# A change to a kernel

A Trainium2 kernel in raw Bass. Each change is traced through the code before it is run; then its result is given, and at the end why.

## The inputs

From the reference program:

~~~python
D_MODEL = 1024
BATCH = 1
SEQ = 512
DEPTH = 2
DEC_BATCH = 1
DEC_SEQ = 32
PAST_LEN = 256
CHUNK = 64
N_A_LAYERS = DEPTH // 2
N_B_LAYERS = DEPTH - N_A_LAYERS
CONV_CH = D_MODEL
CONV_WIDTH = 31
N_HEADS = 16
QK_NOPE = 64
QK_ROPE = 32
V_HEAD = 64
KV_LORA = 256
Q_LORA = 512
ROPE_THETA = 10000.0
QBLOCK = 128
NORM_EPS = 1e-6
ATTN_SCALE = 1.0 / math.sqrt(QK_NOPE + QK_ROPE)
kernel_name = 'yoco_conformer_conv_mla_stream_step'
_drawn_inputs = setup_inputs
def setup_inputs(seed: int = 0) -> dict:
    key = jax.random.key(seed)
    ks = jax.random.split(key, 24)
    f32 = jnp.float32
    nrm = lambda k, shape, fan: jax.random.normal(k, shape, f32) * (fan ** -0.5)
    gain = lambda k, shape: 1.0 + 0.05 * jax.random.normal(k, shape, f32)
    small = lambda k, shape: 0.02 * jax.random.normal(k, shape, f32)
    return {
        'x_prompt': jax.random.normal(ks[0], (BATCH, SEQ, D_MODEL), f32),
        'x_sample': jax.random.normal(ks[1], (DEC_BATCH, DEC_SEQ, D_MODEL), f32),
        'state_conv': jax.random.normal(ks[2], (N_A_LAYERS, DEC_BATCH, CONV_WIDTH - 1, CONV_CH), f32),
        'cache_kv_latent': jax.random.normal(ks[3], (DEC_BATCH, PAST_LEN, KV_LORA), f32),
        'cache_k_rope': jax.random.normal(ks[4], (DEC_BATCH, PAST_LEN, QK_ROPE), f32),
        'g_pre': gain(ks[5], (DEPTH, D_MODEL)),
        'g_post': gain(ks[6], (DEPTH, D_MODEL)),
        'w_a_in': nrm(ks[7], (N_A_LAYERS, D_MODEL, 3 * CONV_CH), D_MODEL),
        'w_a_dw': nrm(ks[8], (N_A_LAYERS, CONV_WIDTH, CONV_CH), CONV_WIDTH),
        'b_a_dw': small(ks[9], (N_A_LAYERS, CONV_CH)),
        'g_a_ln': gain(ks[10], (N_A_LAYERS, CONV_CH)),
        'b_a_ln': small(ks[11], (N_A_LAYERS, CONV_CH)),
        'w_a_out': nrm(ks[12], (N_A_LAYERS, CONV_CH, D_MODEL), CONV_CH),
        'g_kv_in': gain(ks[13], (D_MODEL,)),
        'w_kv_a': nrm(ks[14], (D_MODEL, KV_LORA + QK_ROPE), D_MODEL),
        'g_kv_a': gain(ks[15], (KV_LORA,)),
        'w_kv_b': nrm(ks[16], (KV_LORA, N_HEADS * (QK_NOPE + V_HEAD)), KV_LORA),
        'w_b_in': nrm(ks[17], (N_B_LAYERS, D_MODEL, Q_LORA + N_HEADS * V_HEAD), D_MODEL),
        'g_q_a': gain(ks[18], (N_B_LAYERS, Q_LORA)),
        'w_q_b': nrm(ks[19], (N_B_LAYERS, Q_LORA, N_HEADS * (QK_NOPE + QK_ROPE)), Q_LORA),
        'w_b_out': nrm(ks[20], (N_B_LAYERS, N_HEADS * V_HEAD, D_MODEL), N_HEADS * V_HEAD),
    }
def setup_inputs(seed=0):
    import zlib
    import numpy as np
    out = dict(_drawn_inputs(seed))
    spreads = {}
    factors = {}
    for name, (base, spread) in spreads.items():
        noise = np.random.default_rng([zlib.crc32(name.encode()), seed]).standard_normal(out[name].shape)
        drawn = base * np.exp(spread * noise) if base else spread * noise
        out[name] = __import__('jax').numpy.asarray(drawn.astype(out[name].dtype))
    for name, factor in factors.items():
        out[name] = (out[name] * factor).astype(out[name].dtype)
    return out
~~~

## The kernel

This version passes the check below. Parts that the changes do not touch are left out, as marked.

~~~python
from contextlib import ExitStack
import concourse.bass as bass
from concourse import mybir
F32 = mybir.dt.float32
F32R = mybir.dt.float32r
BF16 = mybir.dt.bfloat16
ALU = mybir.AluOpType
ACT = mybir.ActivationFunctionType
AX_X = mybir.AxisListType.X
P = 128
D = 1024
KD = D // P
SEQ, DEC, PAST = 512, 32, 256
T = SEQ + DEC
HB = T // 2
NB = 2
# ... lines 17 to 22 left out
NG = HEADS // GH
# ... lines 24 to 26 left out
HIST = WIDTH - 1
VCOLS = HIST + SEQ + HIST + DEC
CCOLS = VCOLS - HIST
# ... lines 30 to 39 left out
LAST_DVE_TAPS, PE_TAPS = 10, 13
# ... lines 41 to 52 left out
U_G = U_Z + 2 * KD
GU = KQ + KL
U_BO = U_G + NG * GU
# ... lines 56 to 72 left out
N_IN, N_LN, N_O, N_H, N_KV, N_Q, N_F = 0, 2, (4, 6), (5, 7), 8, 9, 10
# ... lines 74 to 96 left out
         24: (24,), 25: (25,), 28: (26,), 29: (27,), 30: (28,), 31: (29,), 33: (30,), 34: (31,)}
O_EARLY = KD // 2
O_EARLY_DONE = (NG - 1) * NS
O_EARLY_AT = {30: (0, 1), 31: (2, 3)}
# ... lines 101 to 106 stand in the diff
def final_count(tiles, b, m):
    return len(tiles[0]) * b + tiles[b].index(m) + 1
def evacs(eng, n):
    return sum(GTASKS[t % NTASK][3] == eng for t in range(n + 1))
# ... lines 111 to 123 left out
V_BDW = V_DW + 8 * WIDTH
# ... lines 125 to 128 left out
def unit_cols(u):
# ... lines 130 to 133 left out
    if U_G <= u < U_BO and (u - U_G) % GU < KQ:
# ... lines 135 to 142 left out
def build(nc, x_t, state_t, ckv_t, ckr_t, w_in, w_ao, w_kv, w_bi, w_qb, w_kb, w_bo, vecs_d, cc_d, ss_d, krs_d,
          y_out, conv_out, c_out, kr_out):
    ctx = ExitStack()
    with ctx:
# ... lines 147 to 150 left out
        def region(side, *specs):
            st = ExitStack()
            return st, [st.enter_context(nc.sbuf_tensor(n, s, d, side=side)) for n, s, d in specs]
        xT = keep("xT", [P, KD, T])
        zs = keep("zs", [P, KD, T])
# ... lines 156 to 162 left out
        ones = keep("ones", [P, P])
        warm = keep("warm", [1, 1])
        mean_b = keep("mean_b", [P, T])
        rstd_b = keep("rstd_b", [P, T])
# ... lines 167 to 171 left out
        sq = keep("sq", [P, 4, HB], F32, "right")
        left, (act_hi, act_lo, rtop_hi, rtop_lo) = region(
            "left", ("act_hi", [P, KD, T], F32R), ("act_lo", [P, KD, T], F32R),
            ("rtop_hi", [P, 8, 512], F32R), ("rtop_lo", [P, 8, 512], F32R))
        right, (y, v, sig, prod, part, ysums, state) = region(
            "right", ("y", [P, KD, T], F32), ("v", [P, 2, VCOLS], F32), ("sig", [P, T], F32),
            ("prod", [P, PRODS, CCOLS], F32), ("part", [P, 2, CCOLS], F32),
            ("ysums", [P, 2, T], F32), ("state", [P, KD, HIST], F32))
        right.close()
        qn_hi = keep("qn_hi", [P, KQ, T], F32R, "right")
        qn_lo = keep("qn_lo", [P, KQ, T], F32R, "right")
        c_hi = keep("c_hi", [P, KL, KEYS], F32R, "right")
        c_lo = keep("c_lo", [P, KL, KEYS], F32R, "right")
        right, (qa, cf, kr_ps) = region("right", ("qa", [P, KQ, T], F32), ("cf", [P, KL, KEYS], F32),
                                        ("kr_ps", [2 * ROPE, HB], F32))
        right.close()
        left.close()
        left, (kT, probs, qT, vt, ident) = region(
            "left", ("kT", [P, 2 * GH, KEYS], F32), ("probs", [P, 2, 2, 512], F32),
            ("qT", [P, 2 * GH, T], F32), ("vt", [P, 2 * KT, GH * VH], F32),
            ("ident", [P, P], F32))
        right, (pT, rope_a, rope_r) = region(
# ... lines 194 to 200 stand in the diff
            ("o_lo", [P, KD, T], F32R), ("btop_lo", [P, 8, 512], F32R))
        left.close()
        diags = [cc[:, P * i:P * i + P] for i in range(4)] + [kr[:, P * i:P * i + P] for i in range(6)] + [
            ss[:, P * i:P * i + P] for i in range(3)]
        eye = mean_b[:, 0:P]
        ps = ctx.enter_context(nc.psum_tensor("ps", [P, 8, 512], F32))
# ... lines 207 to 212 left out
        conv_out_done, rope_moved, krows_in, outs_done = (
            sem("conv_out_done"), sem("rope_moved"), sem("krows_in"), sem("outs_done"))
        hi_done = sem("hi_done")
# ... lines 216 to 225 left out
        oe_hi, oe_lo = sem("oe_hi"), sem("oe_lo")
        oo_hi, f_evac, fsq_done = sem("oo_hi"), sem("f_evac"), sem("fsq_done")
# ... lines 228 to 234 left out
        osum_done, hsum_done, qsum_done, fsum_done = sem("osum_done"), sem("hsum_done"), sem("qsum_done"), sem("fsum_done")
# ... lines 236 to 238 left out
        oo_lo, y_done = sem("oo_lo"), sem("y_done")
        pool_self, y_done_pool = sem("pool_self"), sem("y_done_pool")
        mask_set = sem("mask_set")
        pool_set, lo_done, v_done, padd_done = sem("pool_set"), sem("lo_done"), sem("v_done"), sem("padd_done")
        yz_lo, xn_lo, c_lo_done, qn_lo_done = sem("yz_lo"), sem("xn_lo"), sem("c_lo_done"), sem("qn_lo_done")
        xstat_done, mt_done, ystat_done, ymean_done, o_done, ostat_done, hstat_done = (
            sem("xstat_done"), sem("mt_done"), sem("ystat_done"), sem("ymean_done"), sem("o_done"), sem("ostat_done"), sem("hstat_done"))
        ptap_done = sem("ptap_done")
        p_done, pstat_done, g_done = sem("p_done"), sem("pstat_done"), sem("g_done")
        scores_done, pt_done, pv_done, f_done, fstat_done = (
# ... lines 249 to 254 stand in the diff
            return flat[:, 1024 * q + 512 - HB:1024 * q + 512 + HB]
        def half_of(q, b):
            return ps[:, 2 * q + b, 512 - HB:512] if b == 0 else ps[:, 2 * q + b, 0:HB]
        def silu_out(n):
            b, k = divmod(n, KD)
            return ps[:, SILU_BANKS[b][k % 2], 0:HB]
        def two(ap):
            return ap.rearrange("p (b t) -> p b t", b=NB)
        def slot(u):
            n = unit_cols(u)
            if u >= U_G:
                m = u - U_G
                if m < NG * GU + KD:
                    return rlow_hi[:, m % 8, 0:n], rlow_lo[:, m % 8, 0:n]
                return btop_hi[:, m % 8, 0:n], btop_lo[:, m % 8, 0:n]
            s = u % RING
            if s < 8:
                return rlow_hi[:, s, 0:n], rlow_lo[:, s, 0:n]
            return rtop_hi[:, s - 8, 0:n], rtop_lo[:, s - 8, 0:n]
        def wait_slot(act, u):
# ... lines 275 to 288 left out
            elif u < U_BO + KD:
# ... lines 290 to 304 left out
        def scale_unit(dve, u):
# ... lines 306 to 308 left out
            nc.vector.tensor_scalar(raw, raw, vecs[:, gain:gain + 1], None, ALU.mult).then_inc(scaled, 1)
        def hi(act, u):
# ... lines 311 to 314 left out
            nc.scalar.activation(slot(u)[0], stage[:, u % STAGES, 0:unit_cols(u)], ACT.Copy).then_inc(hi_done, 1)
# ... lines 316 to 322 left out
        def mm3(out, w, xh, xl, start, stop):
            wh, wl = w
            nc.tensor.matmul(out, wh, xh, start=start, stop=False)
            nc.tensor.matmul(out, wh, xl, start=False, stop=False)
            return nc.tensor.matmul(out, wl, xh, start=False, stop=stop)
        def cols(w, c, n=P):
            return w[0][:, c:c + n], w[1][:, c:c + n]
        block = ctx.enter_context(nc.Block())
        @block.sync
        def _(sp):
            def load(u):
                if u >= STAGES:
                    sp.wait_ge(lo_done, u - STAGES + 1)
                sp.dma_start(stage[:, u % STAGES, 0:unit_cols(u)], unit_src(u)).then_inc(stage_in[u % STAGES], 16)
            for i in range(4):
                b, k = i // 2, KD // 2 * (i % 2)
                sp.dma_start(xT[:, k:k + KD // 2, blk(b)], x_t[:, k:k + KD // 2, blk(b)]).then_inc(x_in[i], 16)
# ... lines 340 to 342 left out
            sp.dma_start(vecs[:], vecs_d).then_inc(vecs_in, 16)
            for u in range(2, 8):
                load(u)
            sp.dma_start(state[:], state_t).then_inc(state_in, 16)
            for j in range(KD):
                for u in range(8 * (j + 1), 8 * (j + 2)):
                    load(u)
                sp.wait_ge(v_done, j + 1)
                sp.dma_start(conv_out[:, j, 0:HIST], v[:, j % 2, SEQ:SEQ + HIST]).then_inc(conv_out_done, 16)
                sp.dma_start(conv_out[:, j, HIST:2 * HIST], v[:, j % 2, VCOLS - HIST:VCOLS]).then_inc(conv_out_done, 16)
            for u in range(U_AO + KD, U_KV):
                load(u)
            sp.wait_ge(ptap_done, 1)
            sp.dma_start(cc[:], cc_d).then_inc(tables_in, 16)
            sp.dma_start(ss[:], ss_d).then_inc(tables_in, 16)
            sp.dma_start(kr[ROPE:2 * ROPE, 0:T], krs_d).then_inc(tables_in, 16)
            sp.dma_start(kr[2 * ROPE:3 * ROPE, T:KEYS], ckr_t).then_inc(cache_in, 16)
            for u in range(U_KV, U_KV + 4):
                load(u)
            sp.wait_ge(yz_lo, 2 * KD)
            sp.dma_start(cf[:, :, T:KEYS], ckv_t).then_inc(cache_in, 16)
            for u in range(U_KV + 4, U_G + GU):
                load(u)
            sp.wait_ge(c_full, KL)
            sp.dma_start(c_out, cf[:, :, 0:T]).then_inc(c_stored, 16)
            sp.wait_ge(kr_done, 2)
            sp.dma_start(kr_out, kr[2 * ROPE:3 * ROPE, 0:T]).then_inc(outs_done, 16)
            for u in range(U_G + GU, U_G + 2 * GU):
                load(u)
            sp.wait_ge(p_done, len(TASKS3))
            sp.wait_ge(mask_set, 6)
            for h in range(2 * GH):
                sp.dma_start(kT[2 * ROPE:QK, h, :], kr[2 * ROPE:QK, :]).then_inc(krows_in, 16)
                sp.dma_start(qT[3 * ROPE:QK, h, :], kr[0:MROWS, 0:T]).then_inc(krows_in, 16)
            for g in range(NG):
                sp.wait_ge(rope_done, 2 * (g + 1))
                for i in range(GH):
                    h = GH * (g % 2) + i
                    for half in range(2):
                        sp.dma_start(qT[NOPE + 16 * half:NOPE + 16 * half + 16, h, :],
                                     rope_r[64 * half + 16 * i:64 * half + 16 * i + 16, g % 2, :]).then_inc(rope_moved, 16)
                if g:
                    first = U_G + GU * (g + 1)
                    for u in range(first, first + GU if g + 1 < NG else UNITS):
                        load(u)
            for n in range(2 * KD):
                b, i = divmod(n, KD)
                m = Y_ORDER[b][i]
                if m in FINAL_DVE[b]:
# ... lines 392 to 398 stand in the diff
        @block.scalar
        def _(act):
            def load_table(func):
                nc.scalar.activation(warm[:], ones[0:1, 0:1], func)
            act.wait_ge(const_set, 1)
            load_table(ACT.Sqrt)
            def xsquare(n):
                b, i = divmod(n, KD // 2)
# ... lines 407 to 413 stand in the diff
                xsquare(n)
            hi(act, 0)
            hi(act, 1)
            xsquare(4)
# ... lines 418 to 423 left out
            for n in range(2 * KD):
                b, k = divmod(n, KD)
                act.wait_ge(u_full, n + 1)
                nc.scalar.activation(act_hi[:, k, blk(b)], ps[:, 6 + n % 2, 0:HB], ACT.Copy).then_inc(uhi_done, 1)
# ... lines 428 to 434 left out
            def ysquare(j):
# ... lines 436 to 438 left out
                nc.scalar.activation(sq[:, 2 * (j % 2):2 * (j % 2) + 2, :], two(y[:, j, :]), ACT.Square).then_inc(ysq_done, 1)
            def tap_product(j, i):
# ... lines 441 to 446 left out
                nc.scalar.activation(prod[:, i % PRODS, :], v[:, j % 2, w:w + CCOLS], ACT.Copy,
                                     scale=vecs[:, V_DW + WIDTH * j + w:V_DW + WIDTH * j + w + 1]).then_inc(prod_done, 1)
            def evac_z(j):
                act.wait_ge(mt_done, 3 * j + 3)
                nc.scalar.activation(zs[:, j, :], joined((3 * j + 2) % 2), ACT.Copy).then_inc(z_evac, 1)
            def gate_silu(j):
                nc.scalar.activation(zs[:, j, :], zs[:, j, :], ACT.Silu).then_inc(gate_done, 1)
            act.wait_ge(state_in, 16)
            for j in range(KD + 1):
# ... lines 456 to 470 left out
                if j < KD:
                    if j >= 2:
                        act.wait_ge(y_ready, j - 1)
                    nc.scalar.activation(v[:, j % 2, HIST + SEQ:2 * HIST + SEQ], state[:, j, :], ACT.Copy).then_inc(state_put, 1)
# ... lines 475 to 498 left out
                if j == KD - 3:
                    act.wait_ge(pool_set, 2)
                    for i in range(PE_TAPS):
                        col = V_DW + WIDTH * (KD - 1) + LAST_DVE_TAPS + i
                        nc.scalar.activation(diags[i], eye, ACT.Copy, scale=vecs[:, col:col + 1]).then_inc(diag_done, 1)
# ... lines 504 to 512 left out
            for b in range(NB):
                nc.scalar.activation(sq[:, 2 + b, :], y[:, KD - 1, blk(b)], ACT.Square).then_inc(ysq_done, 1)
            def mean_square(b):
                act.wait_ge(ymean_done, b + 1)
                nc.scalar.activation(rstd_b[:, blk(b)], ps[:, YMEAN[b], 0:HB], ACT.Square, scale=1.0 / D).then_inc(msq_done, 1)
# ... lines 518 to 521 left out
            def evac_o(n):
                b, m = divmod(n, KD)
                act.wait_ge(o_done, n + 1)
                nc.scalar.activation(y[:, m, blk(b)], ps[:, n % 4, 0:HB], ACT.Square).then_inc(osq_done, 1)
                nc.scalar.activation(zs[:, m, blk(b)], ps[:, n % 4, 0:HB], ACT.Copy).then_inc(o_evac, 1)
            def split_yz(n):
                b, k = divmod(n, KD)
                act.wait_ge(yz_full, n + 1)
                nc.scalar.activation(act_hi[:, k, blk(b)], y[:, k, blk(b)], ACT.Copy).then_inc(yz_hi, 1)
# ... lines 531 to 555 left out
            def hsquare(n):
                b, m = divmod(n, KD)
                act.wait_ge(h_done, n + 1)
                nc.scalar.activation(y[:, m, blk(b)], xT[:, m, blk(b)], ACT.Square).then_inc(hsq_done, 1)
            def xn_split(n):
                b, m = divmod(n, KD)
                act.wait_ge(xn_full, n + 1)
                nc.scalar.activation(act_hi[:, m, blk(b)], zs[:, m, blk(b)], ACT.Copy).then_inc(xn_hi, 1)
            def evac_p(p):
# ... lines 565 to 567 left out
                if kind == "z":
                    nc.scalar.activation(zs[:, m, blk(b)], src, ACT.Silu).then_inc(p_evac, 1)
                elif kind == "q":
                    nc.scalar.activation(y[:, KL + m, blk(b)], src, ACT.Square).then_inc(psq_done, 1)
                    nc.scalar.activation(qa[:, m, blk(b)], src, ACT.Copy).then_inc(p_evac, 1)
                elif m < KL:
                    nc.scalar.activation(y[:, m, blk(b)], src, ACT.Square).then_inc(psq_done, 1)
                    nc.scalar.activation(cf[:, m, blk(b)], src, ACT.Copy).then_inc(p_evac, 1)
                else:
                    if b:
                        act.wait_ge(kr_done, 1)
                    nc.scalar.activation(kr_ps[:], ps[0:2 * ROPE, p % 4, 0:HB], ACT.Copy).then_inc(p_evac, 1)
# ... lines 580 to 623 left out
            for k in range(KL):
                nc.scalar.activation(c_hi[:, k, T:KEYS], cf[:, k, T:KEYS], ACT.Copy).then_inc(c_hi_done, 1)
# ... lines 626 to 633 left out
            for p in range(ZTASK, len(TASKS3)):
# ... lines 635 to 641 left out
                if C_AT <= i < C_AT + KL:
                    k = i - C_AT
                    act.wait_ge(c_full, k + 1)
                    nc.scalar.activation(c_hi[:, k, 0:T], cf[:, k, 0:T], ACT.Copy).then_inc(c_hi_done, 1)
                if Q_AT <= i < Q_AT + KQ:
                    k = i - Q_AT
                    act.wait_ge(qn_full, k + 1)
                    nc.scalar.activation(qn_hi[:, k, :], qa[:, k, :], ACT.Copy).then_inc(qn_hi_done, 1)
            def gevac(n):
# ... lines 651 to 657 left out
                if kind == "nope":
                    for e in range(2):
                        last = nc.scalar.activation(qT[0:NOPE, slot0 + e, blk(half)], ps[64 * e:64 * e + 64, bank, 0:HB], ACT.Copy)
                elif kind == "k":
                    for e in range(2):
                        last = nc.scalar.activation(kT[0:NOPE, slot0 + e, 400 * half:400 * half + 400],
                                                    ps[64 * e:64 * e + 64, bank, 0:400], ACT.Copy)
                else:
                    rows = min(P, KEYS - P * m)
                    last = nc.scalar.activation(vt[0:rows, KT * (g % 2) + m, :], ps[0:rows, bank, 0:GH * VH], ACT.Copy)
# ... lines 668 to 683 left out
            def pt_evac(i):
# ... lines 685 to 687 left out
                nc.scalar.activation(pT[:, 0, 0:n], ps[:, 4, 0:n], ACT.Copy).then_inc(pt_evac_act, 1)
            for i in range(STEPS):
# ... lines 690 to 693 left out
                    gevac(n)
                if i < NITEM:
                    exps(i)
                if i in O_EARLY_AT:
# ... lines 698 to 717 stand in the diff
                oo_split(n)
            for i in range(KD):
                hi(act, U_BO + KD + i)
            for n in range(2 * KD):
                evac_f(n)
                if n == 12:
                    sqrt_of(N_F, 0)
            sqrt_of(N_F + 1, 1)
        @block.vector
        def _(dve):
            self_count = [0]
            def link(ins):
                self_count[0] += 1
                ins.then_inc(dve_self, 1)
                return self_count[0]
            nc.vector.memset(v[:, :, 0:HIST], 0.0)
            nc.vector.memset(ones[:], 1.0).then_inc(const_set, 1)
            def fold(sums, more, got, count, done, after=0):
                dve.wait_ge(got, count)
                if after:
# ... lines 738 to 744 stand in the diff
                bank = {N_IN: 4, N_IN + 1: 5, N_LN: LN_RSTD, N_LN + 1: LN_RSTD, N_O[0]: 4, N_O[1]: 5,
# ... lines 746 to 752 stand in the diff
            for i in range(1, 4):
                fold(y[:, 0:2, blk(0)], y[:, 2 * i:2 * i + 2, blk(0)], xsq_done, i + 1, xsum_done, i - 1 if i > 1 else 0)
            fold(y[:, 0, blk(0)], y[:, 1, blk(0)], xsq_done, 4, xsum_done, 3)
            dve.wait_ge(xstat_done, 1)
            variance(N_IN, ps[:, 4, 0:HB], D, 0)
# ... lines 758 to 764 left out
            for n in range(2 * KD):
                b, k = divmod(n, KD)
                if n == 5:
                    dve.wait_ge(xstat_done, 2)
                    variance(N_IN + 1, ps[:, 5, 0:HB], D, 1)
# ... lines 770 to 773 left out
                nc.vector.scalar_tensor_tensor(out=ps[:, 6 + n % 2, 0:HB], in0=xT[:, k, blk(b)],
                                               scalar=vecs[:, V_PRE0 + k:V_PRE0 + k + 1],
                                               in1=stat(N_IN + b), op0=ALU.mult, op1=ALU.mult).then_inc(u_full, 1)
# ... lines 777 to 779 left out
            def glu(j):
# ... lines 781 to 786 left out
                nc.vector.tensor_tensor(v[:, j % 2, HIST:HIST + SEQ], a[:, 0:SEQ], sig[:, 0:SEQ], ALU.mult)
                nc.vector.tensor_tensor(v[:, j % 2, 2 * HIST + SEQ:VCOLS], a[:, SEQ:T], sig[:, SEQ:T],
                                        ALU.mult).then_inc(v_done, 1)
            def finish(out, a, b):
                nc.vector.tensor_tensor(out[0], a[:, 0:SEQ], b[:, 0:SEQ], ALU.add)
                return nc.vector.tensor_tensor(out[1], a[:, SEQ + HIST:CCOLS], b[:, SEQ + HIST:CCOLS], ALU.add)
            taps_issued = 0
            glu(0)
            for j in range(KD):
# ... lines 796 to 801 left out
                for w in range(taps):
# ... lines 803 to 807 left out
                    if w == 0:
                        ins = nc.vector.tensor_scalar(dst, src, tap, vecs[:, V_BDW + j:V_BDW + j + 1], ALU.mult, ALU.add)
                    elif w == 1:
                        ins = nc.vector.tensor_scalar(dst, src, tap, None, ALU.mult)
                    else:
                        dve.wait_ge(tap_done, taps_issued - 1)
                        ins = nc.vector.scalar_tensor_tensor(out=dst, in0=src, scalar=tap, in1=dst,
                                                             op0=ALU.mult, op1=ALU.add)
                    ins.then_inc(tap_done, 1)
# ... lines 817 to 821 left out
                rest = part[:, j % 2, :]
                finish((rest[:, 0:SEQ], rest[:, SEQ + HIST:CCOLS]), acc[1], rest).then_inc(tap_done, 1)
# ... lines 824 to 826 left out
                ins = finish(outs, acc[0], rest)
                if last:
                    ins.then_inc(tap_done, 1)
# ... lines 830 to 833 left out
                    ins = nc.vector.tensor_tensor(y[:, j, SEQ:T], outs[1], ps[:, 1, 0:DEC], ALU.add)
                ins.then_inc(y_ready, 1)
            def moments(b):
# ... lines 837 to 842 left out
                nc.vector.tensor_scalar(sums, sums, 0.0, EPS, ALU.max, ALU.add).then_inc(var_done, 1)
# ... lines 844 to 847 left out
            def gate(n):
# ... lines 849 to 851 left out
                nc.vector.tensor_tensor(y[:, k, blk(b)], silu_out(n), zs[:, k, blk(b)], ALU.mult).then_inc(yz_full, 1)
# ... lines 853 to 856 left out
            for n in range(2 * KD):
# ... lines 858 to 863 left out
                nc.vector.tensor_tensor(y[:, k, blk(b)], y[:, k, blk(b)], stat(N_LN + b), ALU.mult).then_inc(ln_norm, 1)
# ... lines 865 to 868 left out
            def residual(b, gain, evacuated, count, done, between=None):
                def scale(m):
                    dve.wait_ge(evacuated, count)
# ... lines 872 to 877 left out
                for m in range(KD):
                    following = scale(m + 1) if m + 1 < KD else 0
                    dve.wait_ge(dve_self, scaled_at)
                    nc.vector.tensor_tensor(xT[:, m, blk(b)], ps[:, RES_BANKS[b][m % 3], 0:HB], xT[:, m, blk(b)], ALU.add).then_inc(done, 1)
# ... lines 882 to 884 left out
            def rotate_keys(b):
# ... lines 886 to 893 left out
                nc.vector.tensor_tensor(dst, dst, tmp, ALU.add).then_inc(kr_done, 1)
# ... lines 895 to 909 left out
            for b in range(NB):
# ... lines 911 to 931 left out
                for m in range(KD):
                    nc.vector.tensor_tensor(zs[:, m, blk(b)], stat(N_H[b]), xT[:, m, blk(b)], ALU.mult).then_inc(xn_full, 1)
# ... lines 934 to 967 left out
            for k in range(KL):
                nc.vector.scalar_tensor_tensor(out=cf[:, k, 0:T], in0=cf[:, k, 0:T], scalar=vecs[:, V_KVA + k:V_KVA + k + 1],
                                               in1=rstd_b[:], op0=ALU.mult, op1=ALU.mult).then_inc(c_full, 1)
# ... lines 971 to 974 left out
            for k in range(KQ):
                nc.vector.scalar_tensor_tensor(out=qa[:, k, :], in0=qa[:, k, :], scalar=vecs[:, V_QA + k:V_QA + k + 1],
                                               in1=rstd_b[:], op0=ALU.mult, op1=ALU.mult).then_inc(qn_full, 1)
            def gevac(n):
# ... lines 979 to 984 left out
                if kind == "rope":
# ... lines 986 to 994 left out
                    nc.vector.tensor_tensor(rope_r[:, g % 2, blk(half)], rope_a[:, 0, :], rope_a[:, 1, :],
                                            ALU.add).then_inc(rope_done, 1)
# ... lines 997 to 1008 left out
            def maxima(i):
# ... lines 1010 to 1017 left out
                nc.vector.tensor_scalar(negmax[:, i % 2, 0:heads], rowmax[:, i % 2, 0:heads], -SCALE, None,
                                        ALU.mult).then_inc(max_done, 1)
# ... lines 1020 to 1030 left out
            def normalise(i):
# ... lines 1032 to 1034 left out
                at = link(nc.vector.reciprocal(rinv[:, i % 2, 0:heads], rowsum[:, i % 2, 0:heads]))
                dve.wait_ge(dve_self, at)
                for e in range(heads):
                    last = nc.vector.tensor_scalar(probs[:, i % 2, e, 0:n], probs[:, i % 2, e, 0:n],
                                                   rinv[:, i % 2, e:e + 1], None, ALU.mult)
                last.then_inc(prob_done, 1)
            def gated(i):
                g, s = item(i)
                dve.wait_ge(pv_done, i + 1)
                if s < 8:
                    m, q = 2 * g + s // 4, P * (s % 4)
                    nc.vector.tensor_tensor(zs[:, m, q:q + P], ps[:, out_bank(i), 0:P], zs[:, m, q:q + P], ALU.mult).then_inc(att_done, 1)
                else:
                    dst = zs[:, 2 * g:2 * g + 2, SEQ:T]
                    nc.vector.tensor_tensor(dst, ps[:, out_bank(i), 0:2 * DEC].rearrange("p (m q) -> p m q", m=2), dst,
                                            ALU.mult).then_inc(att_done, 1)
# ... lines 1051 to 1054 left out
            for i in range(STEPS):
# ... lines 1056 to 1063 left out
                    maxima(i)
                if i >= 2:
                    gated(i - 2)
                for n in tasks[1:]:
# ... lines 1068 to 1103 stand in the diff
            pool.wait_ge(pool_set, 1)
            nc.gpsimd.affine_select(out=eye, in_=eye, compare_op=ALU.not_equal, fill=1.0, base=0,
                                    pattern=[[-1, P]], channel_multiplier=1).then_inc(pool_set, 1)
            def xfold1(i):
# ... lines 1108 to 1110 left out
                if i < 4:
                    nc.gpsimd.tensor_tensor(y[:, 0:2, blk(1)], y[:, 0:2, blk(1)], y[:, 2 * i:2 * i + 2, blk(1)],
                                            ALU.add).then_inc(xsum1_done, 1)
                else:
                    nc.gpsimd.tensor_tensor(y[:, 0, blk(1)], y[:, 0, blk(1)], y[:, 1, blk(1)], ALU.add).then_inc(xsum1_done, 1)
# ... lines 1116 to 1120 left out
            def tap_add(j, i):
# ... lines 1122 to 1127 left out
                nc.gpsimd.tensor_tensor(p, prod[:, i % PRODS, :], prod[:, 0, :] if i == 1 else p,
                                        ALU.add).then_inc(padd_done, 1)
            def fold(j, squares):
                n = folds(j)
                sums = ysums[:, squares, :]
                new = sq[:, 2 * (j % 2):2 * (j % 2) + 2, :] if squares else y[:, j, :]
                old = sums if j > 1 else sq[:, 0:2, :] if squares else y[:, 0, :]
                if squares:
                    pool.wait_ge(ysq_done, j + 1)
                    new, sums = new, two(sums)
                    old = two(old) if j > 1 else old
                else:
                    pool.wait_ge(y_ready, j + 1)
                if n > 2:
                    pool.wait_ge(fold_done, n - 2)
                nc.gpsimd.tensor_tensor(sums, new, old, ALU.add).then_inc(fold_done, 1)
            for j in range(KD + 1):
# ... lines 1145 to 1150 left out
                def add(i):
# ... lines 1152 to 1179 left out
            def rest(full, half, low, n, done, got):
                pool.wait_ge(got, n)
                nc.gpsimd.tensor_tensor(low, full, half.bitcast(F32), ALU.subtract).then_inc(done, 1)
# ... lines 1183 to 1200 left out
            for k in range(KL):
                rest(cf[:, k, T:KEYS], c_hi[:, k, T:KEYS], c_lo[:, k, T:KEYS], k + 1, c_lo_done, c_hi_done)
            def mask_rows(rows, cols, value, first):
                area = kr[rows:rows + MROWS, 0:cols]
# ... lines 1205 to 1207 left out
                nc.gpsimd.affine_select(out=area, in_=area, compare_op=ALU.is_ge, fill=0.0, base=-first,
                                        pattern=[[1, cols]], channel_multiplier=-P).then_inc(mask_set, 1)
                pool.wait_ge(mask_set, steps + 2)
                nc.gpsimd.affine_select(out=area, in_=area, compare_op=ALU.is_ge, fill=0.0, base=first + CHUNK - 1,
                                        pattern=[[-1, cols]], channel_multiplier=P).then_inc(mask_set, 1)
# ... lines 1213 to 1218 left out
            for i in range(2 * KD):
# ... lines 1220 to 1224 left out
                if C_AT <= i < C_AT + KL:
                    k = i - C_AT
                    rest(cf[:, k, 0:T], c_hi[:, k, 0:T], c_lo[:, k, 0:T], KL + k + 1, c_lo_done, c_hi_done)
                if Q_AT <= i < Q_AT + KQ:
                    k = i - Q_AT
                    rest(qa[:, k, :], qn_hi[:, k, :], qn_lo[:, k, :], k + 1, qn_lo_done, qn_hi_done)
            pool.wait_ge(p_done, len(TASKS3))
            nc.gpsimd.memset(ident[:], 0.0).then_inc(pool_set, 1)
            pool.wait_ge(pool_set, 3)
            nc.gpsimd.affine_select(out=ident[:], in_=ident[:], compare_op=ALU.not_equal, fill=1.0, base=0,
# ... lines 1235 to 1241 stand in the diff
                pool.wait_ge(f_evac, F_EVACS)
# ... lines 1243 to 1257 stand in the diff
            def sums(bank, src, k, done=None):
                ins = nc.tensor.matmul(ps[:, bank, 0:HB], ones[:], src, start=k == 0, stop=k == KD - 1)
                if done is not None:
                    ins.then_inc(done, 1)
            pe.wait_ge(const_set, 1)
            def xstat(b):
                pe.wait_ge(xsum1_done if b else xsum_done, 4)
                nc.tensor.matmul(ps[:, 4 + b, 0:HB], ones[:], y[:, 0, blk(b)], start=True, stop=True).then_inc(xstat_done, 1)
            xstat(0)
            def last_taps():
# ... lines 1268 to 1270 left out
                for i in range(PE_TAPS):
                    w = LAST_DVE_TAPS + i
                    first, last = i == 0, i == PE_TAPS - 1
                    nc.tensor.matmul(ps[:, 0, 0:SEQ], diags[i], v[:, (KD - 1) % 2, w:w + SEQ], start=first, stop=last)
                    ins = nc.tensor.matmul(ps[:, 1, 0:DEC], diags[i], v[:, (KD - 1) % 2, w + SEQ + HIST:w + CCOLS],
                                           start=first, stop=last)
                ins.then_inc(ptap_done, 1)
            for j in range(KD):
                if j == 0:
                    for b in range(NB):
                        for k in range(KD):
# ... lines 1282 to 1286 left out
                            for t in range(2):
                                last = mm3(half_of(t, b), cols(slot(k), P * t), act_hi[:, k, blk(b)],
# ... lines 1289 to 1350 left out
            for n in range(O_FIRST, 2 * KD):
# ... lines 1352 to 1356 left out
                product(n % 4, U_AO + 8 * (m // 4), m % 4, b, range(KD),
                        {KD: lambda: ostat(0), KD + 4: lambda: hstat(0)}.get(n)).then_inc(o_done, 1)
# ... lines 1359 to 1493 left out
                                                        start=t == 0, stop=t == 2)
                last.then_inc(pv_done, 1)
            def fproduct(n, kts):
                m, b = FTASKS[n]
# ... lines 1498 to 1505 stand in the diff
                    wait_evacs(NG * NTASK)
                ready(pe, U_BO + k)
                pe.wait_ge(oe_lo, k + 1)
# ... lines 1509 to 1522 left out
                    values(i - 2)
                for n in tasks[1:]:
                    gtask(n)
# ... lines 1526 to 1532 stand in the diff
                    if i < 2:
# ... lines 1534 to 1540 stand in the diff
                for n in range(2, 4):
                    fproduct(n, [k])
            ready(pe, U_BO + KD - 1)
            for k in range(O_EARLY, KD):
# ... lines 1545 to 1560 left out
def kernel(x_prompt, x_sample, state_conv, cache_kv_latent, cache_k_rope,
# ... lines 1562 to 1568 left out
    def tiles(a):
# ... lines 1570 to 1575 left out
    win = tiles(w_a_in[0]).reshape(KD, P, 3, KD, P)
    win = win[:, :, [1, 0, 2]].transpose(3, 0, 1, 2, 4).reshape(KD * KD, P, 3 * P)
    def chunks(a, n=512):
        t = tiles(a)
# ... lines 1580 to 1619 left out
~~~

## The check

Each version is built for the chip and then run in the instruction-level simulator with its race detector on. The run must end, and the outputs must be finite and agree with the reference within bounds. A version can fail by a data race, a semaphore race, a deadlock, NaN or inf, wrong values, a read of memory that it has not written, or a refusal by the build. The simulator fills memory that was never written with NaN and refuses most reads of bytes that still belong to an earlier tile.

## Change 1, to the kernel above

~~~diff
--- before.py
+++ after.py
@@ -101,6 +101,7 @@
 O_LATE = [(0, k) for k in range(O_EARLY, KD)] + [(1, k) for k in range(KD)]
 F_EARLY_AT = 33
 assert not any(STEP_TASKS[F_EARLY_AT:])
+FINAL_TOKENS = ((0, 400), (400, T))
 def f_bank(n):
     return (6, 7)[n] if n < 2 else n % 4
 FTASKS = [(m, b) for c in range(2) for b in range(2) for m in range(4 * c, 4 * c + 4)]
@@ -194,7 +195,7 @@
             "right", ("pT", [P, 2, 512], F32), ("rope_a", [P, 2, HB], F32), ("rope_r", [P, 2, T], F32))
         right.close()
         left.close()
-        right, (fsq,) = region("right", ("fsq", [P, NB, 6, HB], F32))
+        right, (fsq,) = region("right", ("fsq", [P, 6 * T], F32))
         right.close()
         left, (o_hi, btop_hi, o_lo, btop_lo) = region(
             "left", ("o_hi", [P, KD, T], F32R), ("btop_hi", [P, 8, 512], F32R),
@@ -249,6 +250,14 @@
             sem("scores_done"), sem("pt_done"), sem("pv_done"), sem("f_done"), sem("fstat_done"))
         def blk(b):
             return slice(b * HB, (b + 1) * HB)
+        def fblk(b):
+            return slice(*FINAL_TOKENS[b])
+        def flen(b):
+            return FINAL_TOKENS[b][1] - FINAL_TOKENS[b][0]
+        def fsquares(b, i, n=1):
+            first = 6 * FINAL_TOKENS[b][0] + flen(b) * i
+            got = fsq[:, first:first + n * flen(b)]
+            return got if n == 1 else got.rearrange("p (i t) -> p i t", i=n)
         def pair(b0):
             return ps[:, b0:b0 + 2, 0:HB]
         def joined(q):
@@ -392,7 +401,7 @@
                     sp.wait_ge(y_done, final_count(FINAL_DVE, b, m))
                 else:
                     sp.wait_ge(y_done_pool, final_count(FINAL_POOL, b, m))
-                sp.dma_start(y_out[:, m, blk(b)], xT[:, m, blk(b)]).then_inc(outs_done, 16)
+                sp.dma_start(y_out[:, m, fblk(b)], xT[:, m, fblk(b)]).then_inc(outs_done, 16)
             sp.wait_ge(outs_done, 16 * (1 + 2 * KD))
             sp.wait_ge(c_stored, 16)
             sp.wait_ge(conv_out_done, 32 * KD)
@@ -407,7 +416,7 @@
                 act.wait_ge(x_in[n // 2], 16)
                 nc.scalar.activation(y[:, 2 * i:2 * i + 2, blk(b)], xT[:, 2 * i:2 * i + 2, blk(b)], ACT.Square).then_inc(xsq_done, 1)
             def sqrt_of(n, b=None):
-                s = slice(0, T) if b is None else blk(b)
+                s = slice(0, T) if b is None else blk(b) if n < N_F else fblk(b)
                 act.wait_ge(var_done, n + 1)
                 nc.scalar.activation(var_b[:, s], var_b[:, s], ACT.Sqrt).then_inc(sqrt_done, 1)
             for n in range(4):
@@ -698,20 +707,20 @@
                     act.wait_ge(att_done, O_EARLY_DONE)
                     act.wait_ge(scores_done, 2 * O_EARLY_DONE)
                 for k in O_EARLY_AT.get(i, ()):
-                    nc.scalar.activation(o_hi[:, k, blk(0)], zs[:, k, blk(0)], ACT.Copy).then_inc(oe_hi, 1)
+                    nc.scalar.activation(o_hi[:, k, fblk(0)], zs[:, k, fblk(0)], ACT.Copy).then_inc(oe_hi, 1)
                 for u in AHEAD.get(i, ()):
                     hi(act, U_G + u)
             def oo_split(n):
                 b, k = O_LATE[n]
-                nc.scalar.activation(o_hi[:, k, blk(b)], zs[:, k, blk(b)], ACT.Copy).then_inc(oo_hi, 1)
+                nc.scalar.activation(o_hi[:, k, fblk(b)], zs[:, k, fblk(b)], ACT.Copy).then_inc(oo_hi, 1)
             def evac_f(n):
                 m, b = FTASKS[n]
                 act.wait_ge(f_done, n + 1)
                 if m >= 6:
                     act.wait_ge(fsum_done, 1 + b)
-                nc.scalar.activation(fsq[:, b, m if m < 6 else m - 4, :], ps[:, f_bank(n), 0:HB], ACT.Square).then_inc(fsq_done, 1)
+                nc.scalar.activation(fsquares(b, m if m < 6 else m - 4), ps[:, f_bank(n), 0:flen(b)], ACT.Square).then_inc(fsq_done, 1)
                 if n < F_EVACS:
-                    nc.scalar.activation(zs[:, m, blk(b)], ps[:, f_bank(n), 0:HB], ACT.Copy,
+                    nc.scalar.activation(zs[:, m, fblk(b)], ps[:, f_bank(n), 0:flen(b)], ACT.Copy,
                                          scale=vecs[:, V_POST1 + m:V_POST1 + m + 1]).then_inc(f_evac, 1)
             act.wait_ge(att_done, NITEM)
             for n in range(len(O_LATE)):
@@ -738,7 +747,7 @@
                     dve.wait_ge(done, after)
                 nc.vector.tensor_tensor(sums, sums, more, ALU.add).then_inc(done, 1)
             def variance(n, src, count, b=None):
-                s = slice(0, T) if b is None else blk(b)
+                s = slice(0, T) if b is None else blk(b) if n < N_F else fblk(b)
                 dst = var_b[:, s] if b is not None else two(var_b[:])
                 nc.vector.tensor_scalar(dst, src, 1.0 / count, EPS, ALU.mult, ALU.add).then_inc(var_done, 1)
             def stat(n):
@@ -746,7 +755,7 @@
                         N_H[0]: 4, N_H[1]: 5}[n]
                 return ps[:, bank, 0:HB]
             def inverse(n, dst=None, b=None):
-                s = slice(0, T) if b is None else blk(b)
+                s = slice(0, T) if b is None else blk(b) if n < N_F else fblk(b)
                 dve.wait_ge(sqrt_done, n + 1)
                 nc.vector.reciprocal(dst[:, s] if dst is not None else stat(n), var_b[:, s]).then_inc(rstd_done, 1)
                 dve.wait_ge(rstd_done, n + 1)
@@ -1068,36 +1077,36 @@
                     gevac(n)
             for n, (b, k) in enumerate(O_LATE):
                 dve.wait_ge(oo_hi, n + 1)
-                nc.vector.tensor_tensor(o_lo[:, k, blk(b)], zs[:, k, blk(b)], o_hi[:, k, blk(b)].bitcast(F32),
+                nc.vector.tensor_tensor(o_lo[:, k, fblk(b)], zs[:, k, fblk(b)], o_hi[:, k, fblk(b)].bitcast(F32),
                                         ALU.subtract).then_inc(oo_lo, 1)
             for b, more, count in ((0, 2, 4), (1, 2, 8), (0, 4, 10), (0, 2, 12)):
-                fold(fsq[:, b, 0:2, :], fsq[:, b, more:more + 2, :], fsq_done, count, fsum_done, {10: 1, 12: 3}.get(count, 0))
+                fold(fsquares(b, 0, 2), fsquares(b, more, 2), fsq_done, count, fsum_done, {10: 1, 12: 3}.get(count, 0))
             for b in range(NB):
                 dve.wait_ge(fstat_done, b + 1)
-                variance(N_F + b, ps[:, 4 + b, 0:HB], D, b)
+                variance(N_F + b, ps[:, 4 + b, 0:flen(b)], D, b)
                 inverse(N_F + b, rstd_b, b)
                 dve.wait_ge(f_evac, F_EVACS)
                 tiles = FINAL_DVE[b]
                 def scale(i, b=b, tiles=tiles):
                     m = tiles[i]
-                    rstd = rstd_b[:, blk(b)]
+                    rstd = rstd_b[:, fblk(b)]
                     if b and m >= 4:
                         dve.wait_ge(fsq_done, 2 * KD)
-                        out = ps[:, m - 4, 0:HB]
+                        out = ps[:, m - 4, 0:flen(b)]
                         return out, link(nc.vector.scalar_tensor_tensor(
                             out=out, in0=out, scalar=vecs[:, V_POST1 + m:V_POST1 + m + 1], in1=rstd,
                             op0=ALU.mult, op1=ALU.mult))
-                    out = ps[:, 6 + i % 2, 0:HB]
+                    out = ps[:, 6 + i % 2, 0:flen(b)]
                     if i >= 2 and not b:
                         dve.wait_ge(y_done, i - 1)
-                    return out, link(nc.vector.tensor_tensor(out, zs[:, m, blk(b)], rstd, ALU.mult))
+                    return out, link(nc.vector.tensor_tensor(out, zs[:, m, fblk(b)], rstd, ALU.mult))
                 following = scale(0)
                 for i, m in enumerate(tiles):
                     part_of, at = following
                     if i + 1 < len(tiles):
                         following = scale(i + 1)
                     dve.wait_ge(dve_self, at)
-                    nc.vector.tensor_tensor(xT[:, m, blk(b)], part_of, xT[:, m, blk(b)], ALU.add).then_inc(y_done, 1)
+                    nc.vector.tensor_tensor(xT[:, m, fblk(b)], part_of, xT[:, m, fblk(b)], ALU.add).then_inc(y_done, 1)
         @block.gpsimd
         def _(pool):
             nc.gpsimd.memset(eye, 0.0).then_inc(pool_set, 1)
@@ -1235,7 +1244,7 @@
                                     pattern=[[-1, P]], channel_multiplier=1).then_inc(pool_set, 1)
             for u in range(U_G + KD, UNITS):
                 for k in O_EARLY_AT.get({U_BO + 4: 30, U_BO + 5: 31}.get(u), ()):
-                    rest(zs[:, k, blk(0)], o_hi[:, k, blk(0)], o_lo[:, k, blk(0)], k + 1, oe_lo, oe_hi)
+                    rest(zs[:, k, fblk(0)], o_hi[:, k, fblk(0)], o_lo[:, k, fblk(0)], k + 1, oe_lo, oe_hi)
                 lo(pool, u)
             for b in range(NB):
                 pool.wait_ge(rstd_done, N_F + b + 1)
@@ -1243,15 +1252,15 @@
                 tiles = FINAL_POOL[b]
                 base = len(FINAL_POOL[0]) * b
                 for i, m in enumerate(tiles):
-                    nc.gpsimd.tensor_tensor(zs[:, m, blk(b)], zs[:, m, blk(b)], rstd_b[:, blk(b)],
+                    nc.gpsimd.tensor_tensor(zs[:, m, fblk(b)], zs[:, m, fblk(b)], rstd_b[:, fblk(b)],
                                             ALU.mult).then_inc(pool_self, 1)
                     if i:
                         before = tiles[i - 1]
                         pool.wait_ge(pool_self, base + i)
-                        nc.gpsimd.tensor_tensor(xT[:, before, blk(b)], xT[:, before, blk(b)], zs[:, before, blk(b)],
+                        nc.gpsimd.tensor_tensor(xT[:, before, fblk(b)], xT[:, before, fblk(b)], zs[:, before, fblk(b)],
                                                 ALU.add).then_inc(y_done_pool, 1)
                 pool.wait_ge(pool_self, base + len(tiles))
-                nc.gpsimd.tensor_tensor(xT[:, tiles[-1], blk(b)], xT[:, tiles[-1], blk(b)], zs[:, tiles[-1], blk(b)],
+                nc.gpsimd.tensor_tensor(xT[:, tiles[-1], fblk(b)], xT[:, tiles[-1], fblk(b)], zs[:, tiles[-1], fblk(b)],
                                         ALU.add).then_inc(y_done_pool, 1)
         @block.tensor
         def _(pe):
@@ -1498,8 +1507,8 @@
                 for k in kts:
                     if n in FSTAT_SLOTS and k == KD // 2:
                         fstat1(FSTAT_SLOTS[n])
-                    last = mm3(ps[:, f_bank(n), 0:HB], cols(slot(U_BO + 8 * (m // 4) + k), P * (m % 4)), o_hi[:, k, blk(b)],
-                               o_lo[:, k, blk(b)], k == 0, k == KD - 1)
+                    last = mm3(ps[:, f_bank(n), 0:flen(b)], cols(slot(U_BO + 8 * (m // 4) + k), P * (m % 4)), o_hi[:, k, fblk(b)],
+                               o_lo[:, k, fblk(b)], k == 0, k == KD - 1)
                 return last
             def early(k):
                 if k == 0:
@@ -1526,7 +1535,7 @@
             def fstat0():
                 pe.wait_ge(fsum_done, 4)
                 for i in range(2):
-                    last = nc.tensor.matmul(ps[:, 4, 0:HB], ones[:], fsq[:, 0, i, :], start=i == 0, stop=i == 1)
+                    last = nc.tensor.matmul(ps[:, 4, 0:flen(0)], ones[:], fsquares(0, i), start=i == 0, stop=i == 1)
                 last.then_inc(fstat_done, 1)
             def fstat1(slots, last=False):
                 for i in slots:
@@ -1534,7 +1543,7 @@
                         pe.wait_ge(fsum_done, 2)
                     else:
                         pe.wait_ge(fsq_done, {4: 13, 5: 14, 2: 15, 3: 16}[i])
-                    ins = nc.tensor.matmul(ps[:, 5, 0:HB], ones[:], fsq[:, 1, i, :], start=i == 0, stop=last)
+                    ins = nc.tensor.matmul(ps[:, 5, 0:flen(1)], ones[:], fsquares(1, i), start=i == 0, stop=last)
                 return ins
             pe.wait_ge(att_done, NITEM - 1)
             for k in range(O_EARLY):
~~~

### Trace

1. The hunks in order.
- `FINAL_TOKENS = ((0, 400), (400, T))`, with T = 544.
- `fsq` becomes flat, `[P, 6 * T]`.
- New `fblk`, `flen`, `fsquares`.
- SP: `y_out` and `xT` slices.
- ACT: `sqrt_of` slice; `o_hi`/`zs` splits; `evac_f` reads of `ps`, writes of `fsq` and `zs`.
- DVE: `variance` and `inverse` slices; `o_lo` splits; folds; final scaling in banks 6, 7 and 0 to 3; `xT` adds.
- Pool: early `o_lo`, final multiply and add.
- PE: `fproduct`, `fstat0`, `fstat1`, banks 4 and 5.

No printed semaphore count or wait changes.

2. Shapes. `flen(0)` = 400 and `flen(1)` = 144. A product fills 400 × 4 = 1600 bytes of a bank. The Trainium skill (PSUM page) puts a bank at 2 KiB, 512 fp32, and one matmul within one bank, so 400 columns are legal. The slices join to 0:544 without gap or overlap, so each `y_out` column is stored once per m.

3. `fsq` indexing. b = 0 starts at 0 with stride 400, so slot 5 ends at 2400. b = 1 starts at 6 × 400 = 2400 with stride 144, so slot 5 ends at 2400 + 864 = 3264 = 6 × 544. The old size was 2 × 6 × 272 = 3264, so the size is unchanged. `fsquares(b, 0, 2)` is a contiguous run viewed as [P, 2, flen]; both fold operands have that shape.

4. Does a fold meet a slot before it is written? FTASKS gives n 0..3 = (m 0..3, b 0), 4..7 = (0..3, 1), 8..11 = (4..7, 0), 12..15 = (4..7, 1). Fold (0,2,4) adds slots 2,3 after n = 3, and (1,2,8) after n = 7. Fold (0,4,10) adds slots 4,5, written by n = 8,9. m = 6,7 go to slots 2,3 after `fsum_done` reaches 1 + b, which is after the first fold of that half read them. Fold (0,2,12) then follows n = 11. `fstat1` takes slots 4,5,2,3 of b = 1 at `fsq_done` 13 to 16, the right tasks. Closed.

5. Could the changed `fsq` layout meet live `pT`, `rope_a` or `rope_r` bytes? ACT runs `act.wait_ge(att_done, NITEM)` ahead of the first `evac_f`. An `att_done` follows `pv_done`, so the last value product has used `pT`, and all rope work preceded its scores. The order does not depend on the layout.

6. Early split: are tokens 272..399 of `zs` ready for k = 0..3? `gated` writes m = 2g + s // 4, with s = 8 for the decode tokens, so k = 0..3 belong to groups 0 and 1. ACT waits `O_EARLY_DONE` = (NG − 1) × NS, all of groups 0 to 2. The wider read is covered.

7. Early `o_hi` writes lie over `kT`; both regions open from the same left base. Tile k starts at 544 × 4 × k = 2176k. The new end for k = 3 is 6528 + 1600 = 8128 bytes, against 7616. The key evacuation's two halves of 400 give 800 keys, so a `kT` slot is 3200 bytes, and 8128 falls in slot 2. `gated` covers two 128-row tiles of 64-wide heads per group, so GH = 4. Slots are `GH * (g % 2) + i`: group 3 uses 4 to 7, from byte 12800. Group 2's use of slots 0 to 3 is closed by `act.wait_ge(scores_done, 2 * O_EARLY_DONE)`.

8. Early `o_lo` by Pool. `o_hi` and `btop_hi` take 17408 + 16384 = 33792 bytes. `kT` and `probs` take 25600 + 8192 = 33792. So `o_lo` lies exactly over `qT`, with equal 2176-byte rows. Rows 0 to 3 are query slots 0 to 3, last read by group 2; Pool waits `oe_hi`, behind the same ACT wait. The 128 added columns stay in the same row. Closed.

9. Does each product read splits that exist? Early k uses `pe.wait_ge(oe_lo, k + 1)`, and its `o_hi`, `o_lo` are both `fblk(0)`. O_LATE supplies (0, 4..7) and (1, 0..7), now `fblk(1)` = 400:544 throughout. Halves pair with themselves. The late `oo_lo` waits are left out, but the order they count is unchanged.

10. Wider PSUM writes. n = 0,1 use banks 6,7 after `wait_evacs(NG * NTASK)`, so every projection has left them. n = 2,3 use banks 2,3 after `att_done` NITEM − 1. The last value product was issued earlier on PE and needs its scores consumed, so only the last output (columns 0:128) can still be read. Those columns lay inside the old 0:272 too; the last `out_bank` is left out, but the wider products touch the same banks as the old ones, so they add no contact. Each task keeps its own bank, so `start` clears no other open group.

11. `evac_f` overwrites `zs[:, m, fblk(b)]`. Could DVE or Pool still be reading it for `o_lo`? `f_done` for (m, b) needs all eight k of that b, including k = m, through `oe_lo` or `oo_lo`. The reader's slice is the same `fblk(b)`. Ordered.

12. Statistics. In the conditional, `b is None` is tested first; N_F = 10 and 11 fail `n < N_F`, so `variance`, `sqrt_of` and `inverse` all take `fblk`. Earlier calls keep `blk`. `var_b` and `rstd_b` halves are disjoint, so b = 1 does not disturb Pool's read of b = 0. `fstat0` writes 400 columns of bank 4 and `variance` reads 400; bank 5 matches at 144.

13. Final scaling. Banks 6,7 are free after `f_evac` reaches F_EVACS. Within b = 0, `y_done` i − 1 guards reuse. For b = 1 the 0:144 write follows b = 0's adds, but with what wait? `variance`, then `inverse`, whose `rstd_done` wait stands between; the bank columns are a subset of the earlier ones. For m ≥ 4, n = 12..15 use banks n % 4 = m − 4, matching `ps[:, m - 4, 0:flen(b)]`. `scalar_tensor_tensor` has one PSUM input. Pool touches only SBUF.

14. Forecast: the riskiest new access is the 400-column early write of `o_hi` over `kT`, closed by the `scores_done` wait. Every printed producer and consumer moved to the same slice. The remaining risk is in omitted lines. A pass is expected.

Verdict before the run: it passes the check (chance of passing: 88 in 100).

### Result

The version passed the check. It also gave the right result on a Trainium2 chip.

## Why change 1 passed

A near version failed with a data race:

~~~text
RaceCondition: Single-core race (core 0)
WRITE(fsq) without proper synchronization with prior op WRITE(btop_lo) which is Pool instruction #267, but this WRITE is only synchronized with Pool instructions through #263.
Prior Instruction I-4240 :  PL TensorTensor wait:S[hi_done]>=151 out=[dt.float32r@btop_lo_set+3072:[[4096, 128], [1, 512]]] in=[dt.float32@stage_set:[[2560, 128], [1, 512]], dt.float32@btop_hi_set+3072:[[4096, 128], [1, 512]]] op=AluOpType.subtract  update:S[lo_done]++1
[cut]
~~~

From that version to this one (the hunks that bear on the fault; 3 others are left out):

~~~diff
--- before.py
+++ after.py
@@ -196,5 +196,5 @@
         right.close()
         left.close()
-        right, (fsq,) = region("right", ("fsq", [P, NB, 6, FINAL_TOKENS[0][1]], F32))
+        right, (fsq,) = region("right", ("fsq", [P, 6 * T], F32))
         right.close()
         left, (o_hi, btop_hi, o_lo, btop_lo) = region(
@@ -255,4 +255,8 @@
         def flen(b):
             return FINAL_TOKENS[b][1] - FINAL_TOKENS[b][0]
+        def fsquares(b, i, n=1):
+            first = 6 * FINAL_TOKENS[b][0] + flen(b) * i
+            got = fsq[:, first:first + n * flen(b)]
+            return got if n == 1 else got.rearrange("p (i t) -> p i t", i=n)
         def pair(b0):
             return ps[:, b0:b0 + 2, 0:HB]
@@ -715,5 +719,5 @@
                 if m >= 6:
                     act.wait_ge(fsum_done, 1 + b)
-                nc.scalar.activation(fsq[:, b, m if m < 6 else m - 4, 0:flen(b)], ps[:, f_bank(n), 0:flen(b)], ACT.Square).then_inc(fsq_done, 1)
+                nc.scalar.activation(fsquares(b, m if m < 6 else m - 4), ps[:, f_bank(n), 0:flen(b)], ACT.Square).then_inc(fsq_done, 1)
                 if n < F_EVACS:
                     nc.scalar.activation(zs[:, m, fblk(b)], ps[:, f_bank(n), 0:flen(b)], ACT.Copy,
~~~

The place most likely to break is the extent of `fsq`. Its right region is closed before the left region with `btop_lo` is opened, so the two are not reserved together and a larger `fsq` can reach `btop_lo` without a refusal at the build. The code decides this: regions may share bytes only where a wait or an explicit drain orders the engines' conflicting accesses.

The near version declared `[P, NB, 6, FINAL_TOKENS[0][1]]`: 2 × 6 × 400 = 4800 floats, 19200 bytes a partition. This version's `("fsq", [P, 6 * T], F32)` holds 3264 floats, 13056 bytes, as many as the kernel before the change. `fsquares` packs the halves at 0 to 2400 and 2400 to 3264.

The message names the pair: a write of `fsq` against Pool's write of `btop_lo` at element 3072, which is slot 6. The extra 6144 bytes put `fsq` there. In `evac_f` the write follows `act.wait_ge(f_done, n + 1)`. Tasks 0 to 7 (m below 4) use `rlow` weights, so their `f_done` need not cover all of Pool's `btop_lo` writes; the writer was synchronised only through Pool instruction 263, not 267. Which evacuation it was is not named; likely an early one. Packing removes the contact, so no new wait is needed.

The trace in hindsight. Step 3 decided it: 2400 + 864 = 3264 = 2 × 6 × 272, the same extent as before. The trace did not tie that to `btop_lo`; step 5 asked only about `pT`, `rope_a` and `rope_r`, and step 14 ranked `o_hi` over `kT` as riskiest.

Step 10 is false in "Each task keeps its own bank": `f_bank` gives 16 tasks six banks, so tasks 2, 6, 10 and 14 all use bank 2. The waits for that reuse are among left-out lines.

Step 9 rested on left-out `oo_lo` waits, step 10 on the left-out `out_bank`, and step 13 on the unprinted `FINAL_DVE`. The simulator pass settles these for the simulator; the chip run gave the right result.

To carry over. When a buffer is reshaped in a region that is closed before another opens from the opposite side, recount its bytes per partition against the old size; if it grew, check that waits order every access to whatever it now reaches.
